# A change to a kernel

A Trainium2 kernel in raw Bass. Each change is traced through the code before it is run; then its result is given, and at the end why.

## The inputs

From the reference program:

~~~python
D_MODEL = 2048
BATCH = 1
SEQ = 512
DEPTH = 1
DEC_BATCH = 8
DEC_SEQ = 4
PAST_LEN = 2048
PAGE_SIZE = 128
N_HEADS = 8
HEAD_DIM = 128
ATTN_WIDTH = N_HEADS * HEAD_DIM
N_KV_HEADS = 2
GROUP = N_HEADS // N_KV_HEADS
KV_WIDTH = N_KV_HEADS * HEAD_DIM
IDX_HEADS = 16
IDX_DIM = 64
TOPK_MAX = 256
QBLOCK = 128
ROPE_THETA = 10000.0
CONV_WIDTH = D_MODEL - ATTN_WIDTH
CONV_KERNEL = 31
D_FF = -(-8 * D_MODEL // (3 * 256)) * 256
EPS = 1e-6
SPLIT_SIZES = (ATTN_WIDTH, KV_WIDTH, KV_WIDTH, IDX_HEADS * IDX_DIM, IDX_DIM, IDX_HEADS, 2 * CONV_WIDTH)
IN_WIDTH = sum(SPLIT_SIZES)
kernel_name = 'dsa_conformer_hybrid_step'
_gather_rows = jax.vmap(lambda rows, idx: rows[idx])
_drawn_inputs = setup_inputs
def setup_inputs(seed: int = 0) -> dict:
    key = jax.random.key(seed)
    ks = jax.random.split(key, 20)
    f32 = jnp.float32
    n_pages = PAST_LEN // PAGE_SIZE
    n_pool = (DEC_BATCH * n_pages * 5) // 4
    def nrm(k, shape, s):
        return jax.random.normal(k, shape, f32) * s
    page_table = jax.random.permutation(ks[6], n_pool)[:DEC_BATCH * n_pages].reshape(DEC_BATCH, n_pages).astype(jnp.int32)
    return {
        'x_prompt': nrm(ks[0], (BATCH, SEQ, D_MODEL), 1.0),
        'x_sample': nrm(ks[1], (DEC_BATCH, DEC_SEQ, D_MODEL), 1.0),
        'cache_k': nrm(ks[2], (DEPTH, n_pool, PAGE_SIZE, N_KV_HEADS, HEAD_DIM), 1.0),
        'cache_v': nrm(ks[3], (DEPTH, n_pool, PAGE_SIZE, N_KV_HEADS, HEAD_DIM), 1.0),
        'cache_idx_k': nrm(ks[4], (DEPTH, n_pool, PAGE_SIZE, IDX_DIM), 1.0),
        'state_conv': nrm(ks[5], (DEPTH, DEC_BATCH, CONV_KERNEL - 1, CONV_WIDTH), 0.5),
        'page_table': page_table,
        'norm_attn': 1.0 + nrm(ks[7], (DEPTH, D_MODEL), 0.05),
        'w_in': nrm(ks[8], (DEPTH, D_MODEL, IN_WIDTH), D_MODEL ** -0.5),
        'conv_dw': nrm(ks[9], (DEPTH, CONV_KERNEL, CONV_WIDTH), CONV_KERNEL ** -0.5),
        'conv_dw_bias': nrm(ks[10], (DEPTH, CONV_WIDTH), 0.02),
        'conv_ln_g': 1.0 + nrm(ks[11], (DEPTH, CONV_WIDTH), 0.05),
        'conv_ln_b': nrm(ks[12], (DEPTH, CONV_WIDTH), 0.02),
        'w_out': nrm(ks[13], (DEPTH, D_MODEL, D_MODEL), D_MODEL ** -0.5),
        'norm_ffn': 1.0 + nrm(ks[14], (DEPTH, D_MODEL), 0.05),
        'w_gate': nrm(ks[15], (DEPTH, D_MODEL, D_FF), D_MODEL ** -0.5),
        'w_up': nrm(ks[16], (DEPTH, D_MODEL, D_FF), D_MODEL ** -0.5),
        'w_down': nrm(ks[17], (DEPTH, D_FF, D_MODEL), D_FF ** -0.5),
        'norm_final': 1.0 + nrm(ks[18], (D_MODEL,), 0.05),
    }
def setup_inputs(seed=0):
    import zlib
    import numpy as np
    out = dict(_drawn_inputs(seed))
    spreads = {}
    factors = {'conv_dw_bias': 3.185, 'conv_ln_b': 6.484}
    for name, (base, spread) in spreads.items():
        noise = np.random.default_rng([zlib.crc32(name.encode()), seed]).standard_normal(out[name].shape)
        drawn = base * np.exp(spread * noise) if base else spread * noise
        out[name] = __import__('jax').numpy.asarray(drawn.astype(out[name].dtype))
    for name, factor in factors.items():
        out[name] = (out[name] * factor).astype(out[name].dtype)
    return out
~~~

## The kernel

This version passes the check below. Parts that the changes do not touch are left out, as marked.

~~~python
from contextlib import ExitStack, contextmanager
import numpy as np
import concourse.bass as bass
from concourse import mybir
F32 = mybir.dt.float32
F32R = mybir.dt.float32r
BF16 = mybir.dt.bfloat16
I32 = mybir.dt.int32
ALU = mybir.AluOpType
ACT = mybir.ActivationFunctionType
AX = mybir.AxisListType
P = 128
D = 2048
SEQ = 512
B, T = 8, 4
NS = B * T
NT = SEQ + NS
HALF = NT // 2
KT = D // P
NH, NKV, HD = 8, 2, 128
GRP = NH // NKV
IH, ID = 16, 64
PAST, PAGE = 2048, 128
NPG = PAST // PAGE
CW_, CK = 1024, 31
CT = CW_ // P
# ... lines 27 to 31 left out
ASCALE = float(HD) ** -0.5
# ... lines 33 to 37 left out
ND = CK - NA
# ... lines 39 to 41 left out
SLOTS, RSLOTS = 16, 12
SPP = 2
UK = 8
# ... lines 45 to 49 left out
P_K = P_Q + 4
P_V = P_K + 1
P_OUT = P_V + 1
P_FFN = P_OUT + KT // 2
# ... lines 54 to 60 stand in the diff
NB = SGW // RB
PAD = 16
NSK = PAST + NS
SW = [P * (i + 1) for i in range(4)]
SO = [0, 0, 256, 640]
BO = [0, 128, 384, 768]
class Unit:
    def __init__(self, p, q):
        self.n = 4 * p + 2 + q
        self.slot = (2 + q) % RING
        self.fill = p + (2 + q) // RING + 1
        self.first = isinstance(p, int) and self.n < RING
class Chain:
    def __init__(self, eng, sem):
        self.eng, self.sem, self.n, self.reg = eng, sem, 0, 0
    def link(self, ins):
        ins.then_inc(self.sem, 1)
        self.n += 1
        self.eng.wait_ge(self.sem, self.n + self.reg)
    @contextmanager
    def loop(self, start, end, per):
        n0 = self.n
# ... lines 83 to 87 left out
def build(nc, a, o):
    with ExitStack() as ctx:
# ... lines 90 to 93 left out
        def at(name, shape, dt, offset):
            return nc.alloc_sbuf_tensor_at(name, shape, dt, offset=base + offset)
# ... lines 96 to 101 left out
        ident = at("ident", [P, P], F32, C0)
        ones = at("ones", [P, P], F32, C0 + 512)
        identb = at("identb", [P, P], BF16, C0 + 1024)
        vec = at("vec", [P, 56], F32, C0 + 1280)
        cw = at("cw", [P, CT, CK], F32, C0 + 1504)
        stat = at("stat", [P, 64], F32, C0 + 2496)
        S0 = C0 + 2816
        qT = at("qT", [P, 8, NT], F32, S0)
        kT = at("kT", [P, NKV, NT], F32, S0 + 17408)
        vN = at("vN", [P, 5, 256], F32, S0 + 21760)
        biasS = at("biasS", [P, SGW], BF16, S0 + 26880)
        biasP = at("biasP", [P, 1280], BF16, S0 + 31040)
        qpad = at("qpad", [P, B, NKV, 32], F32, S0 + 33600)
# ... lines 115 to 117 left out
        rstd1 = at("rstd1", [P, NT], F32, S0 + 45376)
        kiT = at("kiT", [P, NT], F32, S0 + 47552)
# ... lines 120 to 132 left out
        xN = [at("xN0", [P, D], F32, R0), at("xN1", [P, D], F32, R0 + 8192), at("xN2", [P, D], F32, S0 + 54336),
              at("xN3", [P, D], F32, S0 + 17408), at("xN4", [P, D], F32, R0 + 16384)]
        xg = at("xg", [P, 2, 4, P], F32, S0 + 49728)
# ... lines 136 to 145 stand in the diff
        rel = at("rel", [P, 2, 512], F32, S0 + 17408)
        wT = at("wT", [IH, NT], F32, S0 + 21760)
        qiS = at("qiS", [P, B, 2, IH, T], F32, S0 + 23936)
# ... lines 149 to 152 left out
        rt = at("rt", [P, NT], F32, R0 + 23936)
        gbuf = at("gbuf", [P, SEQ + CK - 1 + B * (CK - 1 + T)], F32, R0)
        y = at("y", [P, CT, NT], F32, R0 + 3264)
        ga = at("ga", [P, NT], F32, R0 + 20672)
        sg = at("sg", [P, NT], F32, R0 + 22848)
        tg = at("tg", [P, P], F32, R0 + 26112)
        stN = at("stN", [120, 2, CW_], F32, S0)
        stT = at("stT", [P, CT, B * (CK - 1)], F32, S0 + 8192)
        cout = at("cout", [CK - 1 + NS, CW_], F32, S0 + 26880)
        tapS = at("tapS", [P, B, T, CK], F32, S0 + 17408)
        y2 = at("y2", [P, SEQ], F32, S0 + 21760)
# ... lines 164 to 173 left out
        kpT = at("kpT", [P, 2, NKV, 512], F32, R0 + 16384)
        pS = at("pS", [P, NSK], F32, S0 + 36672)
        pST = at("pST", [P, 17, P], F32, S0 + 44992)
# ... lines 177 to 190 left out
        page = at("page", [P, B * NPG], I32, R0 + 27136)[64:65, :]
        m8 = at("m8", [P, 4, 8], F32, S0 + 36416)
        ps = ctx.enter_context(nc.psum_tensor("ps", [P, 8, 512], F32))
        s_raw = [sem(f"s_raw{i}") for i in range(RING)]
        s_hi, s_lo = sem("s_hi"), sem("s_lo")
# ... lines 196 to 198 left out
        s_vec, s_const = sem("s_vec"), sem("s_const")
        s_ct, s_cc = sem("s_ct"), sem("s_cc")
        s_xn = [sem(f"s_xn{i}") for i in range(5)]
        s_xt, s_xe, s_xg, s_xh, s_xl = sem("s_xt"), sem("s_xe"), sem("s_xg"), sem("s_xh"), sem("s_xl")
        s_ssq = sem("s_ssq")
        s_sp = [sem("s_sp0"), sem("s_sp1")]
        s_sqrt, s_sums, s_rd = sem("s_sqrt"), sem("s_sums"), sem("s_rd")
        s_dve, s_pool = sem("s_dve"), sem("s_pool")
# ... lines 207 to 228 left out
        s_pg = [sem(f"s_pg{i}") for i in range(SLOTS)]
        s_pgp = [sem(f"s_pgp{i}") for i in range(SLOTS)]
        s_chunk = sem("s_chunk")
        s_kca, s_kcd, s_ks = sem("s_kca"), sem("s_kcd"), sem("s_ks")
        s_gb, s_gm, s_gp, s_gn, s_gt, s_gc, s_gh, s_gl = (sem("s_g" + x) for x in "bmpntchl")
# ... lines 234 to 250 left out
        kc = a["cache_k"][0].rearrange("n s k d -> n s (k d)")
        vc = a["cache_v"][0].rearrange("n s k d -> n s (k d)")
        ic = a["cache_idx_k"][0]
        NPOOL = ic.shape[0]
# ... lines 255 to 266 left out
        def pv_bank(kv):
            rows = ps[:, (4, 7)[kv], 0:P].rearrange("p (b v g t) -> p b v g t", b=4, v=NKV, g=GRP)
            return rows[:, :, kv, :, :].rearrange("p b g t -> p g b t")
        def mixed(x, kv, g):
            c0 = SEQ + 4 * T * g
            return x[:, GRP * kv:GRP * kv + GRP, c0:c0 + 4 * T].rearrange("p g (b t) -> p g b t", b=4)
        def rows_out(eng, dst, src, last, width, sem_done):
            eng.copy(dst[:, 0:4, :], src.rearrange("p (i d) -> p i d", i=4))
            eng.copy(dst[0:NS, 4, :], last).then_inc(sem_done, 1)
        def store_rows(eng, prompt, sample, src, sem_done):
            eng.dma_start(prompt.rearrange("(i p) d -> p i d", p=P), src[:, 0:4, :]).then_inc(sem_done, 16)
            eng.dma_start(sample, src[0:NS, 4, :]).then_inc(sem_done, 16)
        def index_pages(eng, b, g0, g1, landed):
            if b >= IB:
                eng.wait_ge(s_it, 2 * (b - IB + 1))
            with eng.Fori(g0, g1) as g:
                pg = eng.value_load(page[0:1, bass.ds(b * NPG + g, 1)], min_val=0, max_val=NPOOL - 1)
                eng.dma_start(idxN[:, b % IB, bass.ds(g, 1), :].rearrange("p a d -> p (a d)"),
                              ic[bass.ds(pg, 1), :, :].rearrange("a s d -> (a s) d")).then_inc(landed[b % IB], 16)
# ... lines 286 to 305 stand in the diff
            def load(u, src, k=UK, cols=P):
                if not u.first:
                    sp.wait_ge(s_lo, u.n - RING + 1)
# ... lines 309 to 316 stand in the diff
            for hf in range(2):
                load(Unit(0, 2 + hf), col(w_in, COL_QI + P, hf))
            with sp.Fori(1, 4) as i:
# ... lines 320 to 325 left out
            sp.wait_ge(s_page, 16)
            for b in range(IB, B):
                index_pages(sp, b, NPG // 2, NPG, s_iks)
            with sp.Fori(1, 8) as i:
                conv_input(i)
            with sp.Fori(0, 4) as i:
                for q in range(4):
                    load(Unit(P_Q + i, q), col(w_in, COL_Q + 256 * i + P * (q // 2), q % 2))
            for q in range(8):
                load(Unit(P_K, q), col(w_in, COL_K + P * (q // 2), q % 2))
            page_chunks(sp, 0, SPP, s_pg)
# ... lines 337 to 343 stand in the diff
            sp.wait_ge(s_sp[1], 32)
            sp.wait_ge(s_gl, 4)
            for s in range(2):
                residual(0, s)
            with sp.Fori(1, 8) as i:
                for q in range(4):
                    load(Unit(P_OUT + i, q), col(w_out, 256 * i + P * (q // 2), q % 2))
                    if q % 2:
                        sp.wait_ge(s_ev, M_OUT + 2 * i + q // 2 - 1)
                        residual(i, q // 2)
            with sp.Fori(0, CH) as c:
                p0 = P_FFN + P_CH * c
                with sp.Fori(0, CJ) as j:
                    for q in range(4):
                        load(Unit(p0 + j, q), col((w_gate, w_up)[q // 2], P * CJ * c + P * j, q % 2))
                with sp.Fori(0, 8) as i:
                    for q in range(4):
                        hf = q % 2
                        load(Unit(p0 + CJ + i, q),
                             w_down[:, bass.ds(CJ * c + DK[0] * hf, DK[hf]), bass.ds(256 * i + P * (q // 2), P)],
                             k=DK[hf])
            sp.wait_ge(s_mm, 2 * M_ALL)
            sp.dma_start(gfb[:, :], a["norm_final"].partition_broadcast(P)).then_inc(s_gf, 16)
            for i in range(5):
                sp.wait_ge(s_yd, i + 1)
                dst = o["y_prompt"][0][P * i:P * i + P, :] if i < 4 else o["y_sample"].rearrange("b t d -> (b t) d")
                sp.dma_start(dst, yo[0:tok[i], i % 2, :]).then_inc(s_yo[i % 2], 16)
            sp.wait_ge(s_yo[0], 48)
            sp.wait_ge(s_yo[1], 32)
            sp.wait_ge(s_kio, 32)
            sp.wait_ge(s_cvo, 48)
            sp.wait_ge(s_ko, 32)
# ... lines 376 to 388 stand in the diff
            nc.gpsimd.memset(stat[:, :], EPS).then_inc(s_pool, 1)
            pool.wait_ge(s_xn[4], 16)
            pool.dma_start(tab[:, :, :], a["c_rope"]).then_inc(s_const, 16)
            for s in range(4):
                pool.dma_start(rowselF[NS * s:NS * s + NS, :, :], a["c_rowsel"]).then_inc(s_const, 16)
            pool.dma_start(causF[:, :], a["c_caus"]).then_inc(s_const, 16)
            for kb in range(4):
                pool.wait_ge(s_xe, 5 * (kb + 1))
                pool.dma_start(xT_dram[:, 4 * kb:4 * kb + 4, :], xT[:, kb % 2, :, :]).then_inc(s_sp[kb % 2], 16)
# ... lines 398 to 403 stand in the diff
            for b in range(B):
                index_pages(pool, b, 0, NPG if b < IB else NPG // 2, s_ik)
                if b == IB - 1:
                    pool.wait_ge(s_ia, 3 * IH)
                    for i in range(1, 4):
                        v = scP[:, SO[i] + SW[i] - P:SO[i] + SW[i]]
                        nc.gpsimd.affine_select(out=v, in_=v, compare_op=ALU.is_ge, fill=INVALID, base=0,
                                                pattern=[[-1, P]], channel_multiplier=1).then_inc(s_pool, 1)
# ... lines 412 to 415 left out
            pool.dma_start(o["conv_sample"][0][:, 0:CK - 1 - T, :], a["state_conv"][0][:, T:CK - 1, :]
# ... lines 417 to 428 left out
            def sampled_products(c):
# ... lines 430 to 432 left out
                for t in range(T):
                    nc.gpsimd.tensor_tensor(tapS[:, :, t, :], gs[:, :, t:t + CK], cw[:, bass.ds(c, 1), :].to_broadcast(
                        [P, B, CK]), ALU.mult).then_inc(s_smul, 1)
# ... lines 436 to 447 left out
            pool.wait_ge(s_co, CT)
            pool.dma_start(o["conv_prompt"][0, 0], cout[0:CK - 1, :]).then_inc(s_cvo, 16)
# ... lines 450 to 460 left out
            for c in range(CT):
# ... lines 462 to 468 left out
            store_rows(pool, o["v_prompt"][0, 0].rearrange("s k d -> s (k d)"),
                     o["v_sample"][0].rearrange("b t k d -> (b t) (k d)"), vN, s_vo)
            page_chunks(pool, SPP, 4, s_pgp)
        @block.scalar
        def _(act):
            def hi(u, cols=P):
                act.wait_ge(s_raw[u.slot], 16 * u.fill)
# ... lines 476 to 496 stand in the diff
                nc.scalar.copy(xhi[:, 4 * kb:4 * kb + 4, P * i:P * i + tok[i]], xg[:, n % 2, :, 0:tok[i]]
                               ).then_inc(s_xh, 1)
            for n in range(20):
                kb, i = divmod(n, 5)
                if i == 0 and kb >= 2:
                    act.wait_ge(s_sp[kb % 2], 16 * (kb // 2))
                act.wait_ge(s_xt, n + 1)
                nc.scalar.copy(xT[:, kb % 2, :, P * i:P * i + tok[i]],
# ... lines 505 to 514 stand in the diff
                for q in range(4):
                    hi(Unit(p, 4 + q))
            with act.Fori(0, 4) as i:
                hi4(P_QI + i)
# ... lines 519 to 545 left out
            for c in range(CT):
                act.wait_ge(s_stt, c + 1)
                nc.scalar.copy(stT[:, c, :], ps[:, 4 + c % 4, 0:240]).then_inc(s_stc, 1)
# ... lines 549 to 551 left out
            def state_rows(c):
                act.wait_ge(s_tt, c + 1)
                nc.scalar.copy(cout[:, bass.ds(c * P, P)], ps[0:CK - 1 + NS, 6, 0:P]).then_inc(s_co, 1)
            def tap_products(c, a0, a1):
                for k in range(a0, a1):
# ... lines 557 to 562 left out
                    nc.scalar.activation(dst, gbuf[:, ND + k:ND + k + SEQ], ACT.Copy,
                                         scale=cw[:, bass.ds(c, 1), ND + k]).then_inc(s_tap, 1)
# ... lines 565 to 589 left out
            act.wait_ge(s_sums, 3)
            nc.scalar.activation(halves(rl[:, :]), ps[:, 4:6, 0:HALF], ACT.Sqrt, bias=stat[:, 0:1], scale=1.0 / CW_
                                 ).then_inc(s_sqrt, 1)
            hi4(P_Q + 3)
            for c in range(CT):
                act.wait_ge(s_yn, c + 1)
                nc.scalar.activation(y[:, c, :], y[:, c, :], ACT.Silu, bias=vec[:, 48 + c:49 + c],
                                     scale=vec[:, 40 + c:41 + c]).then_inc(s_ysl, 1)
# ... lines 598 to 600 left out
            act.wait_ge(s_ysl, CT)
            act.wait_ge(s_mm, 2 * M_OUT)
            for c in range(CT):
                nc.scalar.copy(xhi[:, 8 + c, :], y[:, c, :]).then_inc(s_yh, 1)
# ... lines 605 to 608 left out
            for x in range(32 + 3):
                if x < 32:
# ... lines 611 to 614 left out
                    nc.scalar.activation(pP[:, x % 3, 0:w], ps[:, (4, 5, 0, 1)[x % 4], 0:w], ACT.Exp,
                                         bias=stat[:, 24 + x % 4:25 + x % 4], scale=ASCALE,
                                         accum_out=stat[:, 28 + x % 4:29 + x % 4]).then_inc(s_p, 1)
                if 0 <= x - 2 < 32:
# ... lines 619 to 623 left out
                    nc.scalar.copy(pPT[:, z % 2, 0:nb, :], ps[:, (6, 2)[z % 2], 0:P * nb].rearrange(
                        "p (k n) -> p k n", k=nb)).then_inc(s_pc, 1)
                if x >= 3 and (x - 3) % 4 == 3:
                    z = x - 3
                    act.wait_ge(s_o, z + 1)
                    h0, q0 = z % 8 - 3, P * (z // 8)
                    nc.scalar.copy(xhi[:, h0:h0 + 4, q0:q0 + P], ps[:, (7, 3)[z // 4 % 2], :].rearrange(
# ... lines 631 to 640 stand in the diff
                else:
                    act.wait_ge(s_gt, 5)
                nc.scalar.activation(pS[:, :], score_row, ACT.Exp, bias=stat[:, 32:33], scale=ASCALE,
                                     accum_out=stat[:, 33:34]).then_inc(s_gp, 1)
                for c in range(5):
# ... lines 646 to 648 left out
                    if c < 4:
                        nc.scalar.copy(pST[:, 4 * c:4 * c + 4, :], ps[:, 5 + c % 2, :].rearrange(
                            "p (k n) -> p k n", k=4)).then_inc(s_gc, 1)
                    else:
# ... lines 653 to 659 stand in the diff
                    nc.scalar.copy(mixed(xhi, kv, g), pv_bank(kv)).then_inc(s_gh, 1)
            def square(j):
                act.wait_ge(s_h, j + 1)
                act.wait_ge(s_sqs, j + 1)
# ... lines 664 to 670 left out
            for k in range(KT):
                nc.scalar.copy(xhi[:, k, :], hg[:, k, :]).then_inc(s_n2h, 1)
            act.wait_ge(s_sums, 4)
            nc.scalar.activation(halves(rstd2[:, :]), ps[:, 4:6, 0:HALF], ACT.Sqrt, bias=stat[:, 0:1], scale=1.0 / D
                                 ).then_inc(s_sqrt, 1)
            def ffn_act(c, last):
                p0 = P_FFN + P_CH * c
                with act.Fori(0, CJ) as j:
# ... lines 679 to 685 left out
                    nc.scalar.copy(tile_of(hidh, j), halves(ut[:, :])).then_inc(s_hh, 1)
# ... lines 687 to 691 left out
            for i in range(5):
# ... lines 693 to 695 left out
                nc.scalar.activation(junk2[0:tok[i], :], row_banks(i), ACT.Square,
                                     accum_out=stat[0:tok[i], 40 + i:41 + i]).then_inc(s_ys, 1)
                act.wait_ge(s_ys, 2 * i + 1)
                nc.scalar.activation(stat[0:tok[i], 48 + i:49 + i], stat[0:tok[i], 40 + i:41 + i], ACT.Sqrt,
                                     bias=stat[0:tok[i], 0:1], scale=1.0 / D).then_inc(s_ys, 1)
        @block.vector
        def _(dve):
# ... lines 703 to 708 left out
            def x_low(n):
                kb, i = divmod(n, 5)
                dve.wait_ge(s_xh, n + 1)
# ... lines 712 to 718 stand in the diff
                if n >= 2:
                    dve.wait_ge(s_xl, n - 1)
                ve.tensor_tensor(xg[:, n % 2, :, 0:tok[i]],
                                 xT[:, kb % 2, :, P * i:P * i + tok[i]],
                                 vec[:, 4 * kb:4 * kb + 4].unsqueeze(2).to_broadcast([P, 4, tok[i]]), ALU.mult
                                 ).then_inc(s_xg, 1)
                if n >= 1:
                    x_low(n - 1)
# ... lines 727 to 753 stand in the diff
            c1, s1, c2, s2 = (halves(tab[:, n, :]) for n in range(4))
            rt2 = halves(rt[:, :])
            dve.wait_ge(s_mm, 3)
# ... lines 757 to 818 left out
            dve.wait_ge(s_const, 16 * NCONST)
# ... lines 820 to 828 left out
            dve.wait_ge(s_pool, 6)
# ... lines 830 to 851 left out
            ve.memset(gbuf[:, 0:CK - 1], 0.0).then_inc(s_xs, 1)
            even_taps, odd_taps = ps[:, 4, 0:SEQ], ps[:, 5, 0:SEQ]
            def taps(c, k0, k1):
                for k in range(k0, k1):
# ... lines 856 to 859 left out
                    elif k == 1:
                        ve.tensor_scalar(odd_taps, gbuf[:, 1:1 + SEQ], wk, None, ALU.mult).then_inc(s_conv, 1)
# ... lines 862 to 866 left out
            def convolved(c):
# ... lines 868 to 872 left out
                ve.tensor_scalar(ys, ys, vec[:, bass.ds(32 + c, 1)], None, ALU.add).then_inc(s_ssum, 1)
# ... lines 874 to 879 left out
            def gated(c):
# ... lines 881 to 890 left out
                ve.tensor_copy(tg[:, CK - 1:CK - 1 + NS].rearrange("p (b t) -> p b t", b=B), gs[:, :, CK - 1:]).then_inc(s_tg, 1)
# ... lines 892 to 948 left out
            def chosen_bias():
                rank, mark = cum[:, 1, :, PAD:], cum[:, 0, :, PAD:]
                keys = scK[:, :].rearrange("p (b n) -> p b n", b=NB)
# ... lines 952 to 966 left out
            dve.wait_ge(s_stc, CT)
# ... lines 968 to 975 left out
            dve.wait_ge(s_tg, CT)
# ... lines 977 to 983 left out
            dve.wait_ge(s_sums, 2)
# ... lines 985 to 990 left out
            dve.wait_ge(s_sqrt, 2)
# ... lines 992 to 1008 left out
            for x in range(32 + 4):
# ... lines 1010 to 1019 left out
                if 0 <= x - 1 < 32:
# ... lines 1021 to 1023 left out
                    ve.tensor_scalar(pP[:, z % 3, 0:SW[z // 8]], pP[:, z % 3, 0:SW[z // 8]],
                                     stat[:, 28 + z % 4:29 + z % 4], None, ALU.mult).then_inc(s_pn, 1)
# ... lines 1026 to 1044 left out
                    h0, q0 = z % 8 - 3, P * (z // 8)
                    ve.tensor_tensor(xlo[:, h0:h0 + 4, q0:q0 + P],
                                     ps[:, (7, 3)[z // 4 % 2], :].rearrange("p (k n) -> p k n", k=4),
                                     xhi[:, h0:h0 + 4, q0:q0 + P].bitcast(F32), ALU.subtract).then_inc(s_ol, 1)
# ... lines 1049 to 1058 stand in the diff
                dve.wait_ge(s_gp, g + 1)
                ch.link(ve.reciprocal(stat[:, 33:34], stat[:, 33:34]))
                ve.tensor_scalar(pS[:, :], pS[:, :], stat[:, 33:34], None, ALU.mult).then_inc(s_gn, 1)
                if g == 1:
# ... lines 1063 to 1065 left out
                for kv in range(NKV):
                    dve.wait_ge(s_gh, 2 * g + kv + 1)
                    ve.tensor_tensor(mixed(xlo, kv, g), pv_bank(kv), mixed(xhi, kv, g).bitcast(F32),
# ... lines 1069 to 1071 left out
            def residual(j, s, count):
# ... lines 1073 to 1075 left out
                ve.tensor_scalar(tile_of(hg, j), tile_of(h, j), vec[:, bass.ds(16 + j, 1)], None, ALU.mult
# ... lines 1077 to 1085 left out
            dve.wait_ge(s_sqrt, 3)
# ... lines 1087 to 1123 left out
        def _(pe):
            te = nc.tensor
            def unit(u, slot, hf, k=UK, k0=0, cols=P, xh=xhi, xl=xlo, as_ready=None, t0=0, t1=None):
                pe.wait_ge(s_lo, u.n + 1)
                for t in range(t0, t1 or k):
                    if as_ready is not None:
                        pe.wait_ge(as_ready, k0 + t + 1)
                    for w, x in ((whi, xh), (whi, xl), (wlo, xh)):
                        for half in range(2):
                            ins = te.matmul(ps[0:cols, 2 * slot + half, 0:HALF], w[:, u.slot, t, 0:cols],
                                            x[:, k0 + t, HALF * half:HALF * half + HALF],
                                            start=(hf == 0 and t == 0 and w is whi and x is xh),
                                            stop=(hf == 1 and t == k - 1 and w is wlo))
                if t == k - 1:
                    ins.then_inc(s_mm, 1)
            def tile(p, s, as_ready=None):
                if not (isinstance(p, int) and p == 0 and s == 0):
                    pe.wait_ge(s_ev, 2 * p + s)
                for hf in range(2):
                    unit(Unit(p, 2 * s + hf), s, hf, k0=UK * hf, as_ready=as_ready)
# ... lines 1144 to 1154 stand in the diff
                    r = tok[i]
                    if kb == 0:
                        pe.wait_ge(s_xn[i], 16)
                    if n >= 4:
                        pe.wait_ge(s_xe, n - 3)
                    for k in range(4):
                        ins = te.transpose(ps[:, 4 + n % 4, P * k:P * k + r],
# ... lines 1162 to 1183 stand in the diff
            pe.wait_ge(s_proj, 1)
            for i in range(4):
                ins = te.transpose(ps[:, 7, IH * i:IH * i + IH], wT[:, P * i:P * i + P], ident[0:IH, 0:IH])
            ins.then_inc(s_wt, 1)
# ... lines 1188 to 1190 left out
            for i in range(1, 4):
                for hh in range(IH):
# ... lines 1193 to 1195 left out
                    te.matmul(ps[:, 4 + n % 4, 0:SW[i]], qT[p0:p0 + 64, hh // 2, P * i:P * i + P],
# ... lines 1197 to 1199 left out
            for i in range(4):
                te.transpose(ps[:, 4, ID * i:ID * i + ID], kiT[0:64, P * i:P * i + P], ident[0:64, 0:64])
            te.transpose(ps[0:NS, 5, 0:ID], kiT[0:64, SEQ:NT], ident[0:64, 0:64]).then_inc(s_nt, 1)
            pe.wait_ge(s_const, 16 * NCONST)
            te.matmul(ps[:, 7, 0:NS], hsel[:, :], wT[:, SEQ:NT], start=True, stop=True).then_inc(s_wt, 1)
# ... lines 1205 to 1216 left out
            for b in range(B):
                pe.wait_ge(s_ik[b % IB], 16 * (NPG if b < IB else NPG + NPG // 2))
                if b >= IB:
                    pe.wait_ge(s_iks[b % IB], 16 * (NPG // 2))
# ... lines 1221 to 1229 left out
                for c in range(3):
# ... lines 1231 to 1237 left out
                    else:
                        te.matmul(ps[0:64, 6 + n % 2, 0:NS], qiS[0:64, b, 0, :, :].rearrange("p h t -> p (h t)"),
                                  kiT[0:64, SEQ:NT], start=True, stop=True).then_inc(s_dt, 1)
# ... lines 1241 to 1252 left out
            pe.wait_ge(s_stc, CT)
            def new_state(c):
# ... lines 1255 to 1257 left out
                te.transpose(ps[:, 6, 0:P], tg[:, :], ident[:, :]).then_inc(s_tt, 1)
# ... lines 1259 to 1267 left out
            pe.wait_ge(s_conv, CN * CT)
            pe.wait_ge(s_ssum, 2 * CT)
            pe.wait_ge(s_co, CT)
# ... lines 1271 to 1274 left out
            ins.then_inc(s_sums, 1)
            pair(P_Q + 2)
            for c in range(CT):
# ... lines 1278 to 1281 left out
                ins.then_inc(s_sqm, 1) if c < CT - 1 else ins.then_inc(s_sums, 1)
# ... lines 1283 to 1293 left out
            pe.wait_ge(s_sqrt, 2)
# ... lines 1295 to 1301 left out
            for x in range(32 + 3):
# ... lines 1303 to 1311 left out
                if 0 <= x - 2 < 32:
# ... lines 1313 to 1316 left out
                    for k in range(z // 8 + 1):
                        ins = te.transpose(ps[:, (6, 2)[z % 2], P * k:P * k + P], pP[:, z % 3, P * k:P * k + P],
                                           ident[:, :])
                    ins.then_inc(s_pt, 1)
                if x >= 3:
# ... lines 1322 to 1326 left out
                    for k in range(i + 1):
                        ins = te.matmul(ps[:, (7, 3)[z // 4 % 2], P * (z % 4):P * (z % 4) + P],
                                        vN[:, k, P * (hh // GRP):P * (hh // GRP) + P], pPT[:, z % 2, k, :],
# ... lines 1330 to 1332 left out
            pe.wait_ge(s_qp, 1)
            pe.wait_ge(s_ol, 8)
            def keys(q):
# ... lines 1336 to 1349 stand in the diff
                    pe.wait_ge(s_gc, 5)
                for c in range(5):
                    w = SEG if c < 4 else NS
# ... lines 1353 to 1377 stand in the diff
                        pe.wait_ge(s_gc, 5 * g + c - 1)
                    if c < 4:
                        for k in range(4):
                            ins = te.transpose(ps[:, 5 + c % 2, P * k:P * k + P],
                                               pS[:, P * (4 * c + k):P * (4 * c + k) + P], ident[:, :])
                    else:
# ... lines 1384 to 1402 stand in the diff
                ins.then_inc(s_ot, 1)
            pe.wait_ge(s_gl, 4)
            pe.wait_ge(s_mix, CT)
# ... lines 1406 to 1408 left out
            for half in range(2):
                ins = te.matmul(ps[:, 4 + half, 0:HALF], ones[:, :], sqa[:, HALF * half:HALF * half + HALF],
                                start=True, stop=True)
            ins.then_inc(s_sums, 1)
            def ffn_pe(c, first):
# ... lines 1414 to 1419 left out
                with pe.Fori(0, 8) as i:
                    for s in range(2):
                        pe.wait_ge(s_ev, 2 * (p0 + CJ + i) + s)
                        for hf in range(2):
                            pe.wait_ge(s_hid, CJ * c + (DK[0] if hf == 0 else CJ))
# ... lines 1425 to 1482 left out
~~~

## The check

Each version is built for the chip and then run in the instruction-level simulator with its race detector on. The run must end, and the outputs must be finite and agree with the reference within bounds. A version can fail by a data race, a semaphore race, a deadlock, NaN or inf, wrong values, a read of memory that it has not written, or a refusal by the build. The simulator fills memory that was never written with NaN and refuses most reads of bytes that still belong to an earlier tile. The race detector takes semaphore waits and drains, with what follows from them, as order. Queue order serves between TensorE's matmuls and transposes, except in the row-tile case below; on another engine it does not order a compute instruction's write after an earlier compute instruction's read, whatever the distance. It also counts as data races, when nothing orders them, two engines on one PSUM bank and 32-partition quadrant, reads included; two matmuls from different row tiles of one tiling mode into one bank and quadrant; and two Pool instructions in which different Q7 cores both read or both write the same 16 partitions, the cores being counted from each operand's start partition. A wait on an engine's compute instruction covers its earlier compute instructions. Most reads of SBUF or PSUM bytes last written under another tensor's name are refused, padding included.

## Change 1, to the kernel above

~~~diff
--- before.py
+++ after.py
@@ -54,7 +54,7 @@
 P_CH = CJ + KT // 2
 P_ALL = P_FFN + CH * P_CH
 M_U, M_OUT, M_FFN, M_ALL = 2 * P_U + 1, 2 * P_OUT + 1, 2 * P_FFN + 1, 2 * P_ALL + 1
-NCONST = 9
+NCONST = 14
 SEG = PAST // 4
 SGW = SEG + NS
 RB = 32
@@ -136,10 +136,11 @@
         rowselF = at("rowselF", [P, 2, P], F32, R0 + 24576)
         causF = at("causF", [P, P], F32, R0 + 25600)
         xT = at("xT", [P, 2, 4, NT], F32, S0)
-        junk = at("junk", [P, D], F32, 32768)
-        vecN = at("vecN", [56, P], F32, S0 + 25600)
+        junk = at("junk", [P, D], F32, 40960)
+        vecN = at("vecN", [40, P], F32, S0 + 25600)
+        vecA = at("vecA", [16, P], F32, S0 + 30208)
         cwN = at("cwN", [CK, CW_], F32, S0 + 26112)
-        diag = at("diag", [P, 5, P], F32, 45056)
+        diag = at("diag", [P, 5, P], F32, S0 + 45376)
         idxN = at("idxN", [P, IB, NPG, ID], F32, R0)
         idxT = at("idxT", [P, 2, NPG // 2, P], F32, R0 + 16384)
         kiN = at("kiN", [P, 5, ID], F32, R0 + 24576)
@@ -286,20 +287,27 @@
         def page_slot(n):
             s = n % SLOTS
             return ring_pages[:, s, :, :] if s < RSLOTS else own_pages[:, s - RSLOTS, :, :]
+        def half_bank(q, kv):
+            return 5 + (2 * q + kv) % 3
+        def page_numbers(eng, g, k0, k1):
+            at0 = [64 * g + NPG * (m % 4) + 4 * (m // 4) for m in range(16)]
+            return [[eng.value_load(page[0:1, p + k:p + k + 1], min_val=0, max_val=NPOOL - 1) for k in range(k0, k1)]
+                    for p in at0]
         def page_chunks(eng, k0, k1, landed):
             eng.wait_ge(s_page, 16)
+            numbers = page_numbers(eng, 0, k0, k1)
             eng.wait_ge(s_mm, 2 * M_OUT)
             for n in range(64):
                 g, v, s = n // 32, n // 16 % 2, n % SLOTS
+                if n == 32:
+                    numbers = page_numbers(eng, 1, k0, k1)
                 if n == RSLOTS:
                     eng.wait_ge(s_mix, CT)
                 if n >= SLOTS:
-                    eng.wait_ge(s_chunk, n - SLOTS + 1)
+                    eng.wait_ge(s_chunk, 2 * (n - SLOTS + 1))
                 for k in range(k0, k1):
-                    at0 = 64 * g + 4 * (n % 16) + k
-                    pg = eng.value_load(page[0:1, at0:at0 + 1], min_val=0, max_val=NPOOL - 1)
                     eng.dma_start(page_slot(n)[:, k, :],
-                                  (kc, vc)[v][bass.ds(pg, 1), :, :].rearrange("a s d -> (a s) d")
+                                  (kc, vc)[v][bass.ds(numbers[n % 16][k - k0], 1), :, :].rearrange("a s d -> (a s) d")
                                   ).then_inc(landed[s], 16)
         @block.sync
         def _(sp):
@@ -309,8 +317,11 @@
                 sp.dma_start(raw[:, u.slot, 0:k, 0:cols], src).then_inc(s_raw[u.slot], 16)
             def col(w, c, hf):
                 return w[:, UK * hf:UK * hf + UK, bass.ds(c, P)]
+            sp.dma_start(ident[:, :], a["c_ident"]).then_inc(s_vec, 16)
+            sp.dma_start(vecA[:, :], a["norm_attn"][0].rearrange("(k p) -> k p", p=P)).then_inc(s_vec, 16)
             for i in range(5):
                 sp.dma_start(xN[i][0:tok[i], :], x_rows[i]).then_inc(s_xn[i], 16)
+            sp.wait_ge(s_xn[3], 16)
             for hf in range(2):
                 load(Unit(-1, 2 + 2 * hf), w_in[:, UK * hf:UK * hf + UK, COL_KI:COL_KI + KIW], cols=KIW)
                 load(Unit(-1, 3 + 2 * hf), col(w_in, COL_QI, hf))
@@ -337,7 +348,7 @@
             def residual(i, s):
                 sp.dma_start(xTr[:, s, :], xT_dram[:, bass.ds(2 * i + s, 1), :].rearrange("p a n -> p (a n)")
                              ).then_inc(s_xr[s], 16)
-            sp.wait_ge(s_chunk, 64 - SLOTS + RSLOTS)
+            sp.wait_ge(s_chunk, 2 * (64 - SLOTS + RSLOTS))
             for q in range(4):
                 load(Unit(P_OUT, q), col(w_out, P * (q // 2), q % 2))
             sp.wait_ge(s_sp[0], 32)
@@ -376,13 +387,11 @@
             sp.wait_ge(s_vo, 32)
         @block.gpsimd
         def _(pool):
-            pool.dma_start(ident[:, :], a["c_ident"]).then_inc(s_vec, 16)
-            pool.dma_start(vecN[0:16, :], a["norm_attn"][0].rearrange("(k p) -> k p", p=P)).then_inc(s_vec, 16)
-            pool.dma_start(vecN[16:32, :], a["norm_ffn"][0].rearrange("(k p) -> k p", p=P)).then_inc(s_vec, 16)
+            pool.dma_start(vecN[0:16, :], a["norm_ffn"][0].rearrange("(k p) -> k p", p=P)).then_inc(s_const, 16)
             for n, name in enumerate(("conv_dw_bias", "conv_ln_g", "conv_ln_b")):
-                pool.dma_start(vecN[32 + 8 * n:40 + 8 * n, :], a[name][0].rearrange("(k p) -> k p", p=P)
-                               ).then_inc(s_vec, 16)
-            pool.dma_start(cwN[:, :], a["conv_dw"][0]).then_inc(s_vec, 16)
+                pool.dma_start(vecN[16 + 8 * n:24 + 8 * n, :], a[name][0].rearrange("(k p) -> k p", p=P)
+                               ).then_inc(s_const, 16)
+            pool.dma_start(cwN[:, :], a["conv_dw"][0]).then_inc(s_const, 16)
             pool.dma_start(page, a["page_table"].rearrange("(o b) n -> o (b n)", o=1)).then_inc(s_page, 16)
             nc.gpsimd.memset(ones[:, :], 1.0).then_inc(s_pool, 1)
             nc.gpsimd.memset(qpad[:, :, :, :], 0.0).then_inc(s_pool, 1)
@@ -398,6 +407,7 @@
             pool.wait_ge(s_xl, 20)
             pool.wait_ge(s_ssq, 5)
             pool.wait_ge(s_caus, 1)
+            pool.wait_ge(s_ct, 2)
             for dst, name in ((hsel, "c_hsel"), (tsel, "c_tsel"), (tailm, "c_tail")):
                 pool.dma_start(dst[:, :], a[name]).then_inc(s_const, 16)
             pool.wait_ge(s_page, 16)
@@ -476,21 +486,15 @@
                 if not u.first:
                     act.wait_ge(s_mm, u.n - RING + 1)
                 nc.scalar.copy(whi[:, u.slot, :, 0:cols], raw[:, u.slot, :, 0:cols]).then_inc(s_hi, 1)
-            act.wait_ge(s_pool, 3)
-            for i in range(5):
+            def squares(i):
                 act.wait_ge(s_xn[i], 16)
                 if i >= 1:
                     act.wait_ge(s_ssq, i)
                 nc.scalar.activation(junk[0:tok[i], :], xN[i][0:tok[i], :], ACT.Square,
                                      accum_out=stat[0:tok[i], 8 + i:9 + i]).then_inc(s_ssq, 1)
-                if i == 2:
-                    act.wait_ge(s_ct, 1)
-                    nc.scalar.copy(vec[:, :], ps[:, 0, 0:56]).then_inc(s_cc, 1)
-                    nc.scalar.copy(cw[:, :, :], ps[:, 1, 0:CT * CK].rearrange("p (c k) -> p c k", c=CT)
-                                   ).then_inc(s_cc, 1)
-            act.wait_ge(s_ssq, 5)
-            nc.scalar.activation(stat[:, 16:21], stat[:, 8:13], ACT.Sqrt, bias=stat[:, 0:1], scale=1.0 / D
-                                 ).then_inc(s_sqrt, 1)
+            act.wait_ge(s_pool, 3)
+            act.wait_ge(s_ct, 1)
+            nc.scalar.copy(vec[:, 0:16], ps[:, 0, 0:16]).then_inc(s_cc, 1)
             def x_high(n):
                 kb, i = divmod(n, 5)
                 act.wait_ge(s_xg, n + 1)
@@ -505,10 +509,21 @@
                                ps[:, 4 + n % 4, :].rearrange("p (k n) -> p k n", k=4)[:, :, 0:tok[i]]).then_inc(s_xe, 1)
                 if n >= 1:
                     x_high(n - 1)
+                if n <= 2:
+                    squares(n)
+                if n in (6, 8):
+                    squares(n // 2)
+                if n == 9:
+                    act.wait_ge(s_ssq, 5)
+                    nc.scalar.activation(stat[:, 16:21], stat[:, 8:13], ACT.Sqrt, bias=stat[:, 0:1], scale=1.0 / D
+                                         ).then_inc(s_sqrt, 1)
                 if n in (5, 10):
                     hi(Unit(-1, 2 if n == 5 else 4), KIW)
                     hi(Unit(-1, 3 if n == 5 else 5))
             x_high(19)
+            act.wait_ge(s_ct, 2)
+            nc.scalar.copy(vec[:, 16:56], ps[:, 4, 0:40]).then_inc(s_cc, 1)
+            nc.scalar.copy(cw[:, :, :], ps[:, 5, 0:CT * CK].rearrange("p (c k) -> p c k", c=CT)).then_inc(s_cc, 1)
             for q in range(4, 6):
                 hi(Unit(-1, 2 + q))
             def hi4(p):
@@ -631,10 +646,10 @@
                         "p (k n) -> p k n", k=4)).then_inc(s_oh, 1)
             for g in range(2):
                 for q in range(16 * g, 16 * g + 16):
-                    act.wait_ge(s_chunk, 16 * g + q + 1)
+                    act.wait_ge(s_chunk, 32 * g + 2 * q + 1)
                     if q >= 2:
-                        act.wait_ge(s_ks, q - 1)
-                    nc.scalar.copy(kpT[:, q % 2, 0, :], ps[:, 5, :]).then_inc(s_kca, 1)
+                        act.wait_ge(s_ks, q // 2)
+                    nc.scalar.copy(kpT[:, q % 2, 0, :], ps[:, half_bank(q, 0), :]).then_inc(s_kca, 1)
                 act.wait_ge(s_gm, g + 1)
                 if g == 0:
                     act.wait_ge(s_o, 32)
@@ -653,7 +668,7 @@
                         nc.scalar.copy(pST[0:NS, 16, :], ps[0:NS, 5, 0:P]).then_inc(s_gc, 1)
                 if g == 1:
                     hi4(P_V)
-                act.wait_ge(s_chunk, 32 * g + 32)
+                act.wait_ge(s_chunk, 64 * g + 64)
                 nc.scalar.copy(oS[:, :], ps[:, 7, 0:256]).then_inc(s_os, 1)
                 act.wait_ge(s_ot, g + 1)
                 for kv in range(NKV):
@@ -712,7 +727,7 @@
                 dst = (slice(None), slice(4 * kb, 4 * kb + 4), slice(P * i, P * i + tok[i]))
                 ve.tensor_tensor(xlo[dst], xg[:, n % 2, :, 0:tok[i]], xhi[dst].bitcast(F32), ALU.subtract
                                  ).then_inc(s_xl, 1)
-            dve.wait_ge(s_cc, 2)
+            dve.wait_ge(s_cc, 1)
             for n in range(20):
                 kb, i = divmod(n, 5)
                 dve.wait_ge(s_xe, n + 1)
@@ -727,27 +742,27 @@
                 if n == 5:
                     lo(Unit(-1, 2), KIW)
                     lo(Unit(-1, 3))
+                if n == 11:
                     dve.wait_ge(s_sqrt, 1)
                     ch.link(ve.reciprocal(stat[:, 16:21], stat[:, 16:21]))
                     for t in range(5):
                         ve.tensor_scalar(diag[0:tok[t], t, 0:tok[t]], ident[0:tok[t], 0:tok[t]],
                                          stat[0:tok[t], 16 + t:17 + t], None, ALU.mult).then_inc(s_rd, 1)
-                if n == 7:
-                    dve.wait_ge(s_sums, 1)
-                    ve.tensor_copy(rstd1[:, 0:SEQ], ps[:, 0, :]).then_inc(s_rd, 1)
-                    ve.tensor_copy(rstd1[:, SEQ:NT], ps[:, 1, 0:NS]).then_inc(s_rd, 1)
                 if n == 10:
                     lo(Unit(-1, 4), KIW)
                     lo(Unit(-1, 5))
             x_low(19)
-            dve.wait_ge(s_vec, 16 * 7)
-            dve.wait_ge(s_const, 16 * 6)
+            dve.wait_ge(s_const, 16 * 11)
             ve.tensor_copy(identb[:, :], ident[:, :])
             ve.tensor_copy(rowsel[:, :, :], rowselF[:, :, :])
             ve.tensor_copy(biasP[:, 0:P], causF[:, :]).then_inc(s_caus, 1)
             lo(Unit(-1, 6))
+            dve.wait_ge(s_sums, 1)
+            ve.tensor_copy(rstd1[:, 0:SEQ], ps[:, 6, :]).then_inc(s_rd, 1)
+            ve.tensor_copy(rstd1[:, SEQ:NT], ps[:, 7, 0:NS]).then_inc(s_rd, 1)
             lo(Unit(-1, 7))
             dve.wait_ge(s_rd, 7)
+            dve.wait_ge(s_cc, 3)
             ch.link(ve.tensor_tensor(tab[:, :, :], tab[:, :, :], rstd1[:, :].unsqueeze(1).to_broadcast([P, 4, NT]),
                                      ALU.mult))
             rs2 = halves(rstd1[:, :])
@@ -1049,10 +1064,10 @@
             assert R1 == KS_ // 8
             for g in range(2):
                 for q in range(16 * g, 16 * g + 16):
-                    dve.wait_ge(s_chunk, 16 * g + q + 1)
+                    dve.wait_ge(s_chunk, 32 * g + 2 * q + 2)
                     if q >= 2:
-                        dve.wait_ge(s_ks, q - 1)
-                    ve.tensor_copy(kpT[:, q % 2, 1, :], ps[:, 6, :]).then_inc(s_kcd, 1)
+                        dve.wait_ge(s_ks, q // 2)
+                    ve.tensor_copy(kpT[:, q % 2, 1, :], ps[:, half_bank(q, 1), :]).then_inc(s_kcd, 1)
                 dve.wait_ge(s_gb, g + 1)
                 ch.link(ve.reduce_max(stat[:, 34:35], score_row, AX.X))
                 ve.tensor_scalar(stat[:, 32:33], stat[:, 34:35], -ASCALE, None, ALU.mult).then_inc(s_gm, 1)
@@ -1144,11 +1159,8 @@
             def pair(p):
                 tile(p, 0)
                 tile(p, 1)
-            pe.wait_ge(s_vec, 16 * 7)
-            te.transpose(ps[:, 0, 0:56], vecN[:, :], ident[0:56, 0:56])
-            for c in range(CT):
-                ins = te.transpose(ps[:, 1, CK * c:CK * c + CK], cwN[:, P * c:P * c + P], ident[0:CK, 0:CK])
-            ins.then_inc(s_ct, 1)
+            pe.wait_ge(s_vec, 16 * 2)
+            te.transpose(ps[:, 0, 0:16], vecA[:, :], ident[0:16, 0:16]).then_inc(s_ct, 1)
             def x_rows_turned(n0, n1):
                 for n in range(n0, min(n1, 20)):
                     kb, i = divmod(n, 5)
@@ -1162,22 +1174,27 @@
                                            xN[i][0:r, P * (4 * kb + k):P * (4 * kb + k) + P], ident[0:r, 0:r])
                     ins.then_inc(s_xt, 1)
             x_rows_turned(0, 9)
-            pe.wait_ge(s_cc, 2)
+            pe.wait_ge(s_cc, 1)
             for kb in range(4):
                 hf, t0 = kb // 2, 4 * (kb % 2)
                 pe.wait_ge(s_xl, 5 * kb + 5)
                 unit(Unit(-1, 2 + 2 * hf), 1, hf, k0=UK * hf, cols=KIW, t0=t0, t1=t0 + 4)
                 x_rows_turned(9 + 5 * kb, 11 + 5 * kb)
-                if kb == 0:
+                unit(Unit(-1, 3 + 2 * hf), 0, hf, k0=UK * hf, t0=t0, t1=t0 + 4)
+                x_rows_turned(11 + 5 * kb, 14 + 5 * kb)
+                if kb == 2:
                     pe.wait_ge(s_pool, 1)
                     pe.wait_ge(s_rd, 5)
+                    pe.wait_ge(s_xe, 20)
                     for i in range(4):
-                        te.matmul(ps[:, 0, P * i:P * i + P], ones[:, :], diag[:, i, :], start=True, stop=True)
-                    te.matmul(ps[:, 1, 0:NS], ones[0:NS, :], diag[0:NS, 4, 0:NS], start=True, stop=True
+                        te.matmul(ps[:, 6, P * i:P * i + P], ones[:, :], diag[:, i, :], start=True, stop=True)
+                    te.matmul(ps[:, 7, 0:NS], ones[0:NS, :], diag[0:NS, 4, 0:NS], start=True, stop=True
                               ).then_inc(s_sums, 1)
-                    pe.wait_ge(s_rd, 7)
-                unit(Unit(-1, 3 + 2 * hf), 0, hf, k0=UK * hf, t0=t0, t1=t0 + 4)
-                x_rows_turned(11 + 5 * kb, 14 + 5 * kb)
+                    pe.wait_ge(s_const, 16 * 11)
+                    te.transpose(ps[:, 4, 0:40], vecN[:, :], ident[0:40, 0:40])
+                    for c in range(CT):
+                        ins = te.transpose(ps[:, 5, CK * c:CK * c + CK], cwN[:, P * c:P * c + P], ident[0:CK, 0:CK])
+                    ins.then_inc(s_ct, 1)
             tile(P_QI, 1)
             with pe.Fori(1, 4) as i:
                 pair(P_QI + i)
@@ -1336,14 +1353,15 @@
                 n = 32 * (q // 16) + q % 16
                 pe.wait_ge(s_pg[n % SLOTS], 16 * SPP * (n // SLOTS + 1))
                 pe.wait_ge(s_pgp[n % SLOTS], 16 * (4 - SPP) * (n // SLOTS + 1))
-                if q >= 1:
-                    pe.wait_ge(s_kca, q)
-                    pe.wait_ge(s_kcd, q)
                 for kv in range(NKV):
+                    if kv == 0 and q >= 2:
+                        pe.wait_ge(s_kcd, q - 1)
+                    if kv == 1 and q >= 1:
+                        pe.wait_ge(s_kca, q)
                     for k in range(4):
-                        ins = te.transpose(ps[:, 5 + kv, P * k:P * k + P], page_slot(n)[:, k, P * kv:P * kv + P],
-                                           ident[:, :])
-                ins.then_inc(s_chunk, 1)
+                        ins = te.transpose(ps[:, half_bank(q, kv), P * k:P * k + P],
+                                           page_slot(n)[:, k, P * kv:P * kv + P], ident[:, :])
+                    ins.then_inc(s_chunk, 1)
             for g in range(2):
                 if g == 1:
                     pe.wait_ge(s_gl, 2)
@@ -1353,25 +1371,22 @@
                     r0, c0 = NS * min(c, 3), SEG * (c // 4)
                     te.matmul(ps[:, c, 0:w], rowsel[r0:r0 + NS, g, :], biasS[r0:r0 + NS, c0:c0 + w], start=True,
                               stop=False, skip_group_check=True)
-                keys(16 * g)
-                for j in range(16):
-                    q = 16 * g + j
-                    b, c = 4 * g + j // 4, j % 4
-                    if j < 15:
-                        keys(q + 1)
-                    r0 = 32 * (j // 4)
-                    pe.wait_ge(s_kca, q + 1)
-                    pe.wait_ge(s_kcd, q + 1)
+                for q in range(16 * g, 16 * g + 16, 2):
+                    keys(q)
+                    keys(q + 1)
+                    c = q % 16 // 4
                     for kv in range(NKV):
-                        ins = te.matmul(ps[r0:r0 + 32, c, :], qpad[:, b, kv, :], kpT[:, q % 2, kv, :],
+                        for u in range(2):
+                            pe.wait_ge((s_kca, s_kcd)[kv], q + u + 1)
+                            b = (q + u) % 4
+                            ins = te.matmul(ps[32 * b:32 * b + 32, c, :], qpad[:, 4 * g + b, kv, :], kpT[:, u, kv, :],
+                                            start=False, stop=True, skip_group_check=True)
+                    ins.then_inc(s_ks, 1)
+                for kv in range(NKV):
+                    for b in range(4):
+                        ins = te.matmul(ps[32 * b:32 * b + 32, 4, 0:NS], qpad[:, 4 * g + b, kv, :], kT[:, kv, SEQ:NT],
                                         start=False, stop=True, skip_group_check=True)
-                    ins.then_inc(s_ks, 1)
-                    if c == 3:
-                        for kv in range(NKV):
-                            ins = te.matmul(ps[r0:r0 + 32, 4, 0:NS], qpad[:, b, kv, :], kT[:, kv, SEQ:NT],
-                                            start=False, stop=True, skip_group_check=True)
-                        if j == 15:
-                            ins.then_inc(s_gb, 1)
+                ins.then_inc(s_gb, 1)
                 pe.wait_ge(s_gn, g + 1)
                 for c in range(5):
                     if c >= 2:
@@ -1384,19 +1399,21 @@
                         ins = te.transpose(ps[0:NS, 5, 0:P], pS[:, PAST:NSK], ident[:, :])
                     ins.then_inc(s_gt, 1)
                 pe.wait_ge(s_gc, 5 * g + 5)
-                for j in range(16):
-                    n = 32 * g + 16 + j
-                    r0 = 32 * (j // 4)
-                    pe.wait_ge(s_pg[n % SLOTS], 16 * SPP * (n // SLOTS + 1))
-                    pe.wait_ge(s_pgp[n % SLOTS], 16 * (4 - SPP) * (n // SLOTS + 1))
+                for c in range(4):
+                    n0 = 32 * g + 16 + 4 * c
+                    for n in range(n0, n0 + 4):
+                        pe.wait_ge(s_pg[n % SLOTS], 16 * SPP * (n // SLOTS + 1))
+                        pe.wait_ge(s_pgp[n % SLOTS], 16 * (4 - SPP) * (n // SLOTS + 1))
                     for k in range(4):
-                        ins = te.matmul(ps[r0:r0 + 32, 7, 0:256], pST[:, 4 * (j % 4) + k, r0:r0 + 32],
-                                        page_slot(n)[:, k, :], start=(j % 4 == 0 and k == 0), stop=False,
-                                        skip_group_check=True)
-                    if j % 4 == 3:
-                        ins = te.matmul(ps[r0:r0 + 32, 7, 0:256], pST[0:NS, 16, r0:r0 + 32], vN[0:NS, 4, :],
-                                        start=False, stop=True, skip_group_check=True)
-                    ins.then_inc(s_chunk, 1)
+                        for b in range(4):
+                            ins = te.matmul(ps[32 * b:32 * b + 32, 7, 0:256], pST[:, 4 * c + k, 32 * b:32 * b + 32],
+                                            page_slot(n0 + b)[:, k, :], start=(c == 0 and k == 0), stop=False,
+                                            skip_group_check=True)
+                    if c == 3:
+                        for b in range(4):
+                            ins = te.matmul(ps[32 * b:32 * b + 32, 7, 0:256], pST[0:NS, 16, 32 * b:32 * b + 32],
+                                            vN[0:NS, 4, :], start=False, stop=True, skip_group_check=True)
+                    ins.then_inc(s_chunk, 8)
                 pe.wait_ge(s_os, g + 1)
                 for kv in range(NKV):
                     ins = te.transpose(ps[:, (4, 7)[kv], 0:P], oS[:, P * kv:P * kv + P], ident[:, :])
~~~

### Trace

1. Hunks in order.
- `NCONST` goes 9 to 14.
- `junk` moves to 40960, `vecN` shrinks to 40 rows, `vecA` is new at S0+30208, and `diag` moves to S0+45376.
- `half_bank` rotates banks 5, 6 and 7. `page_numbers` preloads indices. `s_chunk` waits double.
- SP now loads `ident` and `vecA`, and waits on `s_xn[3]`.
- Pool's vector loads count on `s_const`, and a `s_ct` 2 wait is added.
- ACT spreads its squares over the loop and splits the vec/cw copy.
- DVE builds `diag` at n=11 and copies `rstd1` from banks 6/7 after the loop.
- PE gets a new kb==2 block, the key loop runs in pairs, and the value loop is batch-interleaved.

2. Constant counts. On `s_const`: norm_ffn, three conv vectors and cwN make 5; tab, four rowselF and causF make 6, total 11; hsel, tsel and tailm make 14. `s_vec` has 2. Can a later load satisfy the 16*11 waits? The last three follow Pool's `wait_ge(s_caus, 1)` (DVE is past its wait) and `wait_ge(s_ct, 2)` (PE is past its own). Both waits are exact.

3. Vector columns. vecN rows 0:16 are norm_ffn, 16:24 the conv bias, 24:32 the gain, 32:40 the offset. The copy `vec[:, 16:56]` from `ps[:, 4, 0:40]` puts them at 16, 32, 40 and 48, the columns that users read. vecA supplies 0:16 before `s_cc` 1; DVE reads only `vec[:, 4*kb:4*kb+4]` until its `s_cc` 3 wait. `ident` reaches DVE's diag code through `s_vec`, `s_ct`, `s_cc`.

4. Does `diag` clobber anything? It takes 2560 bytes, S0+45376 to 47936: all of rstd1 and 384 bytes of kiT. xg starts at 49728. A tab of 8704 bytes would fit exactly below at S0+36672, but its address is not printed. DVE writes rstd1 only after `s_sums` 1, when the diag matmuls are complete, and fills all 544 columns. The printed projection work that leads to kiT follows `dve.wait_ge(s_mm, 3)`. That overlap is ordered.

5. vecA ends at S0+30720: above cwN's end at 30208, below biasP at 31040. It is read by the first transpose. vecN ends at 26112, where cwN starts, and both are read before `s_ct` 2.

6. junk covers 40960 to 49152. The ring declarations are left out. `Unit` gives slot (2+q)%RING with n=4p+2+q, which fits RING=4 and 16 KiB rings, so junk should be lo slots 2 and 3. Units n=0 and 1 are written by DVE at n=5, in slots 0 and 1. Units n=2 and 3 come at n=10 after ACT's hi at n=10, which follows `squares(4)` at n=8 and the `s_ssq` 5 wait at n=9. If it were the hi ring instead, the same `s_ssq` wait orders it.

7. Later squares reading xN: are those rows overwritten first? PE still reads them until row block 19, and Pool waits for `s_xl` 20 and `s_ssq` 5 before its index loads into R0. The accumulators 8..12 feed the Sqrt after `s_ssq` 5. Safe.

8. Front pipeline progress. PE turns 0..8, then 9,10 / 11..13 (kb 0), 14,15 / 16..18 (kb 1), 19 (kb 2). kb=0 needs `s_xl` 5 and `s_lo` 2, given by DVE n=5. kb=1 needs `s_xl` 10, given at DVE n=10 with `s_xe` 11; blocks up to 13 are already turned. kb=2 needs `s_xl` 15 and `s_lo` 3 and 4, also available. Its new block needs `s_rd` 5 (DVE n=11, after ACT's Sqrt at n=9), `s_xe` 20 and `s_const` 176; no producer waits on this block first. ACT runs `x_high(19)` before waiting for `s_ct` 2, and its hi(n=4) needs `s_mm` 1 from kb=1. No cycle.

9. Banks in that block: `s_xe` 20 empties 4..7. Sums use 6/7, transposes 4/5, units 0..3. The early vecA transpose in bank 0 is covered by `pe.wait_ge(s_cc, 1)`. The removed `s_rd` 7 wait protected banks 0/1, now not used for sums. The next printed use of bank 7 follows `pair` calls and `s_proj`; those pairs need `s_ev` counts from evictions. The evictor's lines are left out, but DVE's projection code starts after `s_rd` 7 and `s_cc` 3.

10. Key banks. Half h=2q+kv uses 5+h%3. For kv=0 the previous user is h-3 = (q-2, kv 1), and the line waits `s_kcd` q-1. For kv=1 it is (q-1, kv 0), waiting `s_kca` q. First trips: q=0 uses banks 5,6; q=1 uses 7,5 with kca 1; q=2 uses 6,7 with kcd 1, kca 2. Is bank 7 free at q=1? `pe.wait_ge(s_ol, 8)` covers the prompt outputs. At q=16, banks 7 and 5, `s_gl` 2 and `s_gc` 5 cover them.

11. kpT reuse: pair j increments `s_ks` to j+1; q=2 and 3 wait for 1, q=16 waits for 8, q=31 for 15. keys(3) kv=1 needs `s_kca` 3, ACT's q=2 copy, which needs pair 0 only. No deadlock. Chunk waits: ACT q=0 is 1, q=16 is 65; DVE q=16 is 66, q=31 is 96. Group 0 ends at 64, as 32 from keys plus 4*8.

12. Page mapping. Slot m loads batch m%4, pages 4*(m//4)+k. Keys use b=(q+u)%4 and c=q%16//4; values use n0+b with pST block 4*c+k. They match. Loader n=32 waits for 34, met at 40 after value group 0 has read chunks 16..19. SP's 120 is met after g=1, c=2, when chunks through 59 are consumed. Value group c needs four chunks whose slots were freed by keys, so the batching cannot block.

13. Accumulation. Value matmuls interleave four open groups in bank 7, each in its own 32-partition quadrant. The Trainium skill's PSUM page states that groups in different quadrants of one bank are independent, so the four `start` matmuls clear only their own bits. Score matmuls keep `start=False` over the bias, and K=128 column tiles share one row tile. All four b get the tail matmul before `s_gb`.

14. Is `then_inc(s_chunk, 8)` legal? The Trainium skill's overview says that compute semaphores increment by 1, while the call takes a count. No printed compute line uses another value, and whether the builder refuses it is not shown. No wait threshold suffers from the jump.

15. Do 32 live page values exhaust registers? Each loader holds 16 x 2, against one at a time before. The Trainium skill does not give the number. Total loads fall from 128 to 64 per engine. Page bytes are read no later than before, after `s_page`.

16. No printed line gives a race, cycle or wrong index. The riskiest new access is the three-bank rotation, closed by the `s_kcd` q-1 and `s_kca` q waits. What remains is a build refusal over the increment of 8 or live registers. The forecast is a pass.

Verdict before the run: it passes the check (chance of passing: 82 in 100).

### Result

The version passed the check. It also gave the right result on a Trainium2 chip.

## Why change 1 passed

A near version failed with a data race:

~~~text
RaceCondition: Single-core race (core 0)
WRITE(junk_92) without proper synchronization with prior op WRITE(wlo_51) which is DVE instruction #12, but this WRITE is only synchronized with DVE instructions through #10.
Prior Instruction I-4695 : DVE TensorTensor wait:S[s_hi]>=1 out=[dt.float32r@wlo_51_set:[[4096, 128], [128, 8], [1, 80]]] in=[dt.float32@raw_49_set:[[4096, 128], [128, 8], [1, 80]], dt.float32@whi_50_set:[[4096, 128], [128, 8], [1, 80]]] op=AluOpType.subtract  update:S[s_lo]++1
[cut]
~~~

From that version to this one:

~~~diff
--- before.py
+++ after.py
@@ -137,9 +137,9 @@
         causF = at("causF", [P, P], F32, R0 + 25600)
         xT = at("xT", [P, 2, 4, NT], F32, S0)
-        junk = at("junk", [P, D], F32, 32768)
+        junk = at("junk", [P, D], F32, 40960)
         vecN = at("vecN", [40, P], F32, S0 + 25600)
         vecA = at("vecA", [16, P], F32, S0 + 30208)
         cwN = at("cwN", [CK, CW_], F32, S0 + 26112)
-        diag = at("diag", [P, 5, P], F32, 45056)
+        diag = at("diag", [P, 5, P], F32, S0 + 45376)
         idxN = at("idxN", [P, IB, NPG, ID], F32, R0)
         idxT = at("idxT", [P, 2, NPG // 2, P], F32, R0 + 16384)
@@ -408,4 +408,5 @@
             pool.wait_ge(s_ssq, 5)
             pool.wait_ge(s_caus, 1)
+            pool.wait_ge(s_ct, 2)
             for dst, name in ((hsel, "c_hsel"), (tsel, "c_tsel"), (tailm, "c_tail")):
                 pool.dma_start(dst[:, :], a[name]).then_inc(s_const, 16)
~~~

The easiest break was the Square scratch. `squares(3)` and `squares(4)` now run on ScalarE at n=6 and n=8, after VectorE's first `lo` calls at n=5. The message gives `wlo` a 4096-element row, so four slots of 4096 bytes. It shows that `junk` at 32768 met the first unit's write, slot 0.

The instruction counts agree. VectorE issues 11 instructions through n=5 before `lo`, so #12 is `lo(Unit(-1, 2), KIW)`. #10 is the `xg` product of n=5, which `x_high(5)` waits for just before `squares(3)`. Nothing on ScalarE had waited for #12. The message states that missing order.

At 40960 the 8192 bytes are likely slots 2 and 3 (base inferred). VectorE writes these at n=10, and the message shows that `lo` waits on `s_hi`. ScalarE raises the counts for those units after both squares and `act.wait_ge(s_ssq, 5)`.

The `diag` move likely matters too. Address 45056 would be slot 3, filled at n=10, and `diag` is now written at n=11, before the kb=2 and kb=3 matmuls use that slot. At `S0 + 45376` it lies under `rstd1`, which is written only after `s_sums`. That overwrite is not run separately. The rule on order comes from the check and the message.

The trace in hindsight. Step 6 decided it. It placed `junk` in low-part slots 2 and 3 and put their n=10 writes after `squares(4)` and the `s_ssq` 5 wait. The ring size there was inferred because its declaration is left out; the near version's message confirms four slots. Step 4 closed the `diag` move.

Step 9 rested partly on the left-out eviction lines, and step 4 on an unprinted `tab` address. The result settles for this build the doubts of step 14 (`then_inc(s_chunk, 8)` is accepted) and step 15 (32 preloaded page values per loader fit). Step 16 named the bank rotation as riskiest; the near run shows that the scratch placement was a real hazard as well.

To carry over. When work that writes a scratch buffer is moved later in a pipeline, map its bytes onto the ring slots it overlays and check that each slot's first fill is ordered after the scratch's last write.
